# A change to a kernel

A Trainium2 kernel in raw Bass. Each change is traced through the code before it is run; then its result is given, and at the end why.

## The inputs

From the reference program:

~~~python
D_MODEL = 1024
BATCH = 1
SEQ = 512
DEPTH = 1
N_META = 16
CHUNK = 64
META_PAD = (-N_META) % CHUNK
DN_HEADS = 8
DN_DK = 128
DN_DV = 128
DN_QK = DN_HEADS * DN_DK
DN_VW = DN_HEADS * DN_DV
DN_CONV = 5
SC_WIDTH = 1024
SC_CONV = 3
D_FF = -(-8 * D_MODEL // (3 * 256)) * 256
RMS_EPS = 1e-6
L2_EPS = 1e-6
SPLIT_SIZES = [DN_QK, DN_QK, DN_VW, DN_VW, 2 * DN_HEADS, 2 * DN_HEADS,
               SC_WIDTH, SC_WIDTH, SC_WIDTH, D_MODEL, D_MODEL]
W_IN_COLS = sum(SPLIT_SIZES)
SPLIT_POINTS = list(np.cumsum(SPLIT_SIZES)[:-1].tolist())
DEPTH_2 = 2
HEAD_DIM = 64
A_Q_HEADS = D_MODEL // HEAD_DIM
A_KV_HEADS = A_Q_HEADS // 4
IDX_HEADS = 8
IDX_DIM = 64
B_HEADS = D_MODEL // HEAD_DIM
D_FF_2 = 4 * D_MODEL
BLOCK = 128
TOPK_MAX = 256
ROPE_THETA = 10000.0
EPS = 1e-6
N_A = DEPTH_2 // 2
N_B = DEPTH_2 - N_A
A_Q_W = A_Q_HEADS * HEAD_DIM
A_KV_W = A_KV_HEADS * HEAD_DIM
IDX_Q_W = IDX_HEADS * IDX_DIM
A_IN_W = A_SPLITS[-1] + IDX_HEADS
B_W = B_HEADS * HEAD_DIM
def setup_inputs(seed=0):
    out = dict(first_inputs(seed))
    for name, value in second_inputs(seed + 1).items():
        if name != "x":
            out[name + "_2"] = value
    return out
def setup_inputs(seed=0):
    import zlib
    import numpy as np
    out = dict(_drawn_inputs(seed))
    spreads = {}
    factors = {'dn_norm_w': 3.881,
     'a_q_gain_2': 8.0,
     'a_k_gain_2': 8.0,
     'kv_norm_2': 8.0,
     'kv_k_gain_2': 8.0,
     'b_q_gain_2': 8.0}
    for name, (base, spread) in spreads.items():
        noise = np.random.default_rng([zlib.crc32(name.encode()), seed]).standard_normal(out[name].shape)
        drawn = base * np.exp(spread * noise) if base else spread * noise
        out[name] = __import__('jax').numpy.asarray(drawn.astype(out[name].dtype))
    for name, factor in factors.items():
        out[name] = (out[name] * factor).astype(out[name].dtype)
    return out
~~~

## The kernel

This version passes the check below. Parts that the changes do not touch are left out, as marked.

~~~python
from collections import namedtuple
import numpy as np
import concourse.bass as bass
from concourse import mybir
F32 = mybir.dt.float32
F32R = mybir.dt.float32r
ALU = mybir.AluOpType
ACT = mybir.ActivationFunctionType
AX = mybir.AxisListType
P = 128
DM = 1024
KT = DM // P
# ... lines 13 to 15 left out
C = 106
NCH = -(-T // C)
TS = NCH * C
ROWS = [min(C, T - t * C) for t in range(NCH)]
ENDS = [min(C * (t + 1), T) for t in range(NCH)]
H1, NG, GH = 8, 2, 4
# ... lines 22 to 24 left out
LEVELS = 7
# ... lines 26 to 37 left out
def plan_segments():
    segs, at = {}, 0
    def add(name, n, k=KT):
# ... lines 41 to 92 left out
def build_program(nc, io, stop=None, nb=NB):
# ... lines 94 to 121 left out
    ident = keep("ident", [P, P])
    ones = keep("ones", [P, P])
# ... lines 124 to 132 left out
    qkv = r1("qkv", [P, 24 * TS])
# ... lines 134 to 137 left out
    masks = r1("masks", [C, 2, LEVELS, C])
# ... lines 139 to 141 left out
    tok_b = r1("tok_b", [C, NCH, 16])
    tok_cum = r1("tok_cum", [C, 2, NCH, 8])
    tok_neg = r1("tok_neg", [C, 2, NCH, 8])
    tok_bk = r1("tok_bk", [C, 2, NCH, 8])
    chunk_decay = r1("chunk_decay", [P, 2, NCH, 8])
# ... lines 147 to 160 left out
    delta = []
# ... lines 162 to 169 left out
    W4 = GH * C
# ... lines 171 to 174 left out
        d["ks"] = dsb(f"ks{u}", [P, W4])
        d["qd"] = dsb(f"qd{u}", [P, W4])
        d["state"] = dsb(f"state{u}", [P, GH * P])
        d["kt"] = dsb(f"kt{u}", [C, GH * P])
        d["vt"] = dsb(f"vt{u}", [C, GH * P])
# ... lines 180 to 234 left out
    ps = nc.alloc_psum_tensor("ps", [P, 8, 512], F32)
# ... lines 236 to 254 left out
    dpe = [sem("delta_pe0"), sem("delta_pe1")]
    dact = [sem("delta_act0"), sem("delta_act1")]
    ddve = [sem("delta_dve0"), sem("delta_dve1")]
    dpool = [sem("delta_pool0"), sem("delta_pool1")]
# ... lines 259 to 267 left out
    before, total = {}, 0
    for name, seg in SEGS.items():
        before[name] = total
# ... lines 271 to 273 left out
        elif name.startswith("gu"):
# ... lines 275 to 280 left out
    def bank(b, rows=P, n=HT, off=0):
        return ps[0:rows, b, off:off + n]
    def pair_of(b, rows=P):
# ... lines 284 to 286 left out
    def tile_at(buf, m, n=T, off=0):
        step = TS if buf is qkv or buf is oacc else T
        return buf[:, bass.ds(m * step + off, n)]
    def load_weights(sp):
        def load(b):
            wait(sp, lo_done, num(b) - 1)
            sp.dma_start(wraw[:, slot(b) * DM:(slot(b) + 1) * DM],
                         w[bass.ds(num(b), 1)].rearrange("a p n -> (a p) n")).then_inc(raw_full[slot(b)], 16)
        load(Blk(0, 0))
        load(Blk(1, 0))
        with sp.Fori(1, nb // 2) as i:
            for u in range(2):
                src = w[bass.ds(sp.snap(i * 2 + u), 1)].rearrange("a p n -> (a p) n")
# ... lines 300 to 303 left out
    def split_hi(act, b):
# ... lines 305 to 309 left out
        act.activation(wh[:, s * DM:(s + 1) * DM], wraw[:, s * DM:(s + 1) * DM], ACT.Copy).then_inc(hi_done, 1)
    def split_lo(pool, b):
# ... lines 312 to 315 left out
        pool.tensor_tensor(wl[:, s * DM:(s + 1) * DM], wraw[:, s * DM:(s + 1) * DM],
                           wh[:, s * DM:(s + 1) * DM].bitcast(F32), ALU.subtract).then_inc(lo_done, 1)
# ... lines 318 to 335 left out
    def acc(b, rows=P):
# ... lines 337 to 339 left out
    def pool_segment(pool, name):
        seg = SEGS[name]
        last = seg.b0 + seg.n == nb
        blocks(pool, seg, lambda j, u, b: split_lo(pool, nxt(b)), first=1 if seg.b0 == 0 else 0,
               last=1 if last else 0)
    def act_segment(act, name, out, func=ACT.Copy, posts=False, **more):
        seg = SEGS[name]
        last = seg.b0 + seg.n == nb
# ... lines 348 to 355 left out
        blocks(act, seg, body, last=1 if last else 0)
# ... lines 357 to 362 left out
    def split_store(dve, hi, lo, m, x):
        dve.tensor_scalar(tile_at(hi, m), x, 1.0, None, ALU.mult)
        dve.drain()
        return dve.tensor_tensor(tile_at(lo, m), x, tile_at(hi, m).bitcast(F32), ALU.subtract)
    def add_residual(dve):
        def post(j, u):
            return dve.tensor_tensor(tile_at(res, j), tile_at(res, j), stage_at(u), ALU.add)
# ... lines 370 to 372 left out
    def pe_norm(pe):
        k = norms["pe"]
        norms["pe"] += 1
        for m in range(KT):
            pe.wait_ge(nsq, KT * k + m + 1)
            for h in range(2):
                mm = pe.matmul(ps[:, 4 + h, 0:HT], ones[:, :], sq[m % 2][:, h * HT:(h + 1) * HT],
# ... lines 380 to 382 left out
    def act_norm(act):
# ... lines 384 to 390 left out
        act.activation(two(rstd[:, :]), pair_of(4), ACT.Sqrt, bias=eps[:, 0:1],
                       scale=1.0 / DM).then_inc(nroot, 1)
# ... lines 393 to 398 left out
    def dve_norm_apply(dve, gi):
        a = applied["dve"]
        applied["dve"] += 1
        def scale(m, u):
            dve.wait_ge(nlo, KT * a + m + 1)
            dve.scalar_tensor_tensor(stage_at(u), tile_at(res, m), gains[:, bass.ds(m + gi * KT, 1)],
                                     rstd[:, :], ALU.mult, ALU.mult).then_inc(nscaled, 1)
        tiles(dve, KT, scale)
    def act_norm_apply(act, xh):
        a = applied["act"]
        applied["act"] += 1
        def hi(m, u):
            act.wait_ge(nscaled, KT * a + m + 1)
            act.activation(tile_at(xh, m), stage_at(u), ACT.Copy).then_inc(nhi, 1)
        tiles(act, KT, hi)
    def pool_norm_apply(pool, xh, xl):
        a = applied["pool"]
        applied["pool"] += 1
        def lo(m, u):
            pool.wait_ge(nhi, KT * a + m + 1)
            pool.tensor_tensor(tile_at(xl, m), stage_at(u), tile_at(xh, m).bitcast(F32),
                               ALU.subtract).then_inc(nlo, 1)
# ... lines 421 to 426 left out
    def pe_headnorm(pe, n, width):
        k, call = count_heads("pe", n)
        rows = 16
        if k:
            pe.wait_ge(happ, k + 2)
        for m in range(n):
            lhs = win128[:, 15 - m:31 - m] if width == P else win64[:, 14 - 2 * m:30 - 2 * m]
            pe.wait_ge(hsq, k + m + 1)
            for h in range(2):
                mm = pe.matmul(ps[0:rows, 4 + h, 0:HT], lhs, sq[m % 2][:, h * HT:(h + 1) * HT],
# ... lines 437 to 440 left out
        for m in range(n):
            if width == P:
                lhs = ident[0:rows, m:m + 1].broadcast_to([rows, P])
            else:
                lhs = spread[:, m * P:(m + 1) * P]
            pe.wait_ge(happ, k + m + 1)
            for h in range(2):
                mm = pe.matmul(ps[:, 4 + 2 * (m % 2) + h, 0:HT], lhs, hinv[0:rows, h * HT:(h + 1) * HT],
                               start=True, stop=True)
            mm.then_inc(hbc, 1)
    def act_headnorm(act, buf, t0, n, width, scale):
        k, call = count_heads("act", n)
        rows = 16
        def square(m, u):
            act.wait_ge(hused, k + m + 1)
            act.activation(sq[u][:, :], tile_at(buf, m + t0), ACT.Square).then_inc(hsq, 1)
        tiles(act, n, square)
        act.wait_ge(hsum, call + 1)
        act.activation(two(hroot[0:rows, :]), pair_of(4, rows), ACT.Sqrt, bias=eps[0:rows, 0:1],
                       scale=scale).then_inc(hrt, 1)
    def dve_headnorm(dve, buf, t0, n, width, gain, rowscale=None):
        k, call = count_heads("dve", n)
        rows = 16
        dve.wait_ge(hrt, call + 1)
        if width != P:
            dve.tensor_copy(spread[:, :].rearrange("p (k n) -> p k n", n=64),
                            ident[0:rows, 0:16].unsqueeze(2).broadcast_to([rows, 16, 64]))
        last = dve.reciprocal(hinv[0:rows, :], hroot[0:rows, :])
        if rowscale is not None:
            dve.drain()
            last = dve.tensor_scalar(hinv[0:rows, :], hinv[0:rows, :], rowscale, None, ALU.mult)
        last.then_inc(hiv, 1)
        def apply(m, u):
            dve.wait_ge(hbc, k + m + 1)
            dve.scalar_tensor_tensor(two(tile_at(buf, m + t0)), two(tile_at(buf, m + t0)), gain,
# ... lines 476 to 478 left out
    def act_softplus(act, y):
# ... lines 480 to 483 left out
        act.activation(sp[1][:, :], sp[0][:, :], ACT.Exp, scale=-1.0).then_inc(sp_exp, 1)
    def dve_softplus(dve, out_, y):
# ... lines 486 to 489 left out
        dve.tensor_scalar(r, e, 2.0, None, ALU.add)
# ... lines 491 to 498 left out
        for k in range(7, 0, -1):
            dve.drain()
            dve.scalar_tensor_tensor(p, p, 1.0 / (2 * k + 1), q, ALU.add, ALU.mult)
        dve.drain()
        dve.scalar_tensor_tensor(p, p, 1.0, e, ALU.add, ALU.mult)
        dve.tensor_scalar(r, y, 0.0, None, ALU.max)
        dve.drain()
        dve.scalar_tensor_tensor(out_, p, 2.0, r, ALU.mult, ALU.add)
        dve.drain()
    def act_qkv(act):
        def body(j, u, b):
# ... lines 510 to 512 left out
            act.activation(two(cpad[u][:, 2:2 + T]), acc(b), ACT.Copy).then_inc(acc_free, 1)
            if not isinstance(j, int) or j > 0:
                silu(j - 1, 1 - u)
        def silu(j, u):
            act.wait_ge(conv_done, j + 3)
            act.activation(tile_at(qkv, j), cout[u][:, :], ACT.Silu).then_inc(silu_done, 1)
        blocks(act, SEGS["qkv"], body, first=1)
        silu(23, 1)
    def dve_qkv(dve):
# ... lines 522 to 524 left out
        dve.memset(qkv[:, :].rearrange("p (k t) -> p k t", t=TS)[:, :, T:TS], 0.0)
        dve.drain()
        def body(j, u, b):
# ... lines 528 to 530 left out
            for k in range(5):
                tap = convw[:, bass.ds(j * 5 + k, 1)]
                if k == 0:
                    last = dve.tensor_scalar(o, cpad[u][:, 0:T], tap, None, ALU.mult)
                else:
                    dve.drain()
                    last = dve.scalar_tensor_tensor(o, cpad[u][:, k:k + T], tap, o, ALU.mult, ALU.add)
            last.then_inc(conv_done, 1)
        blocks(dve, SEGS["qkv"], body)
# ... lines 540 to 547 left out
    def dve_decay(dve):
        dve.memset(gdec[:, T:TS], 0.0)
        dve.memset(beta[:, T:TS], 0.0)
# ... lines 551 to 555 left out
    def pe_prep(pe):
        pe.wait_ge(prep_dve, 1)
        for c in range(NCH):
            pe.transpose(ps[0:C, 4, c * 16:(c + 1) * 16], gdec[:, c * C:(c + 1) * C], ident[0:16, 0:16])
            mm = pe.transpose(ps[0:C, 5, c * 16:(c + 1) * 16], beta[:, c * C:(c + 1) * C], ident[0:16, 0:16])
        mm.then_inc(prep_pe, 1)
        pe.wait_ge(prep_act, 3)
        for u in range(2):
            g = tok_g[:, :, 8 * u:8 * u + 8]
            pe.matmul(ps[0:C, 6, CW * u:CW * (u + 1)].rearrange("p (c h) -> p c h", h=8), tri[:, u, :], g,
                      start=True, stop=True)
            mm = pe.matmul(ps[:, 7, CW * u:CW * (u + 1)].rearrange("p (c h) -> p c h", h=8), ones[0:C, :], g,
                           start=True, stop=True)
            for c in range(NCH):
                mm = pe.matmul(ps[0:16, 2 * u + c // 4, (c % 4) * C:(c % 4 + 1) * C], tok_g[:, c, :],
                               tri[:, u, :], start=True, stop=True)
        mm.then_inc(prep_pe, 1)
    def act_prep(act):
        act.wait_ge(prep_pe, 1)
        act.activation(tok_g[:, :, :], ps[0:C, 4, 0:NCH * 16].rearrange("p (c h) -> p c h", h=16),
                       ACT.Copy).then_inc(prep_act, 1)
        act.activation(tok_b[:, :, :], ps[0:C, 5, 0:NCH * 16].rearrange("p (c h) -> p c h", h=16),
                       ACT.Copy).then_inc(prep_act, 1)
        act.wait_ge(prep_pe, 2)
        flat = ps[0:C, 6, 0:2 * CW].rearrange("p (u c h) -> p u (c h)", u=2, h=8)
        act.activation(tok_cum[:, :, :, :].rearrange("p u c h -> p u (c h)"), flat, ACT.Copy).then_inc(prep_act, 1)
        act.activation(tok_neg[:, :, :, :].rearrange("p u c h -> p u (c h)"), flat, ACT.Exp).then_inc(prep_act, 1)
        act.activation(chunk_decay[:, :, :, :].rearrange("p u c h -> p u (c h)"),
                       ps[:, 7, 0:2 * CW].rearrange("p (u c h) -> p u (c h)", u=2, h=8), ACT.Exp)
        for u in range(2):
            act.activation(scum[:, u, 0:4 * C], ps[0:16, 2 * u, 0:4 * C], ACT.Copy)
            last = act.activation(scum[:, u, 4 * C:TS], ps[0:16, 2 * u + 1, 0:TS - 4 * C], ACT.Copy)
        last.then_inc(prep_act, 1)
        act.wait_ge(prep_dve, 2)
        act.activation(tok_bk[:, :, :, :], tok_bk[:, :, :, :], ACT.Exp).then_inc(prep_act, 1)
    def dve_prep(dve):
        dve.wait_ge(prep_act, 6)
        flat = "p u c h -> p u (c h)"
        dve.tensor_scalar(tok_neg[:, :, :, :], tok_neg[:, :, :, :], -1.0, None, ALU.mult)
        dve.scalar_tensor_tensor(tok_bk[:, :, :, :].rearrange(flat), tok_cum[:, :, :, :].rearrange(flat), -1.0,
                                 ps[0:C, 7, 0:2 * CW].rearrange("p (u c h) -> p u (c h)", u=2, h=8),
                                 ALU.mult, ALU.add).then_inc(prep_dve, 1)
        dve.wait_ge(prep_act, 7)
# ... lines 599 to 605 stand in the diff
                body(g, c, g * NCH + c)
    def chunk_of(u, c):
# ... lines 608 to 613 stand in the diff
        def body(g, c, n):
# ... lines 615 to 710 stand in the diff
            pool.sem_inc(dpool[u], 1)
        q3 = qkv[:, :].rearrange("p (h t) -> p h t", t=TS)
        def body(g, c, n):
            t0 = [pool.snap(chunk_of(u, c) * C) for u in range(2)]
            h0 = pool.snap(g * GH)
# ... lines 716 to 726 stand in the diff
                                   .broadcast_to([16, GH, C]), ALU.mult).then_inc(dpool[u], 1)
            for u in range(2):
                pool.tensor_copy(heads4(delta[u]["qs"], C), q3[:, bass.ds(h0, GH), bass.ds(t0[u], C)]
                                 ).then_inc(dpool[u], 1)
            for u in range(2):
                d = delta[u]
# ... lines 733 to 791 stand in the diff
            ccs = [dve.snap(chunk_of(u, c)) for u in range(2)]
            tok0 = [dve.snap(ccs[u] * C) for u in range(2)]
# ... lines 794 to 866 stand in the diff
            with dve.Fori(0, NCH) as c:
                body(g, c, g * NCH + c)
    def act_sc(act):
        b0 = SEGS["sc"].b0
        act.wait_ge(post_done, before["sc"] + 2)
        with act.Fori(0, 4) as i:
            for v in range(6):
                b = Blk(b0 + v, i * 3)
                split_hi(act, nxt(b))
                act.wait_ge(block_done, num(b) + 1)
                if v % 3 == 0:
                    act.wait_ge(post_done, i * 2 + (before["sc"] + v // 3 + 2))
                o = (bst[:, :], stage_at(0), stage_at(1))[v % 3]
                act.activation(two(o), acc(b), ACT.Copy).then_inc(acc_free, 1)
    def dve_sc(dve):
        b0 = SEGS["sc"].b0
        dve.memset(pc[:, 0:1], 0.0)
        dve.memset(pc[:, T + 1:T + 2], 0.0)
        with dve.Fori(0, 4) as i:
            for v in range(2):
                m = i * 2 + v
                dve.drain()
                dve.wait_ge(acc_free, i * 6 + (b0 + 3 * v + 3))
                dve.tensor_tensor(pc[:, 1:T + 1], stage_at(0), stage_at(1), ALU.mult)
                dve.drain()
                o = stage_at(0)
                for k in range(3):
                    tap = scw[:, bass.ds(m * 3 + k, 1)]
                    if k == 0:
                        dve.tensor_scalar(o, pc[:, 0:T], tap, None, ALU.mult)
                    else:
                        dve.scalar_tensor_tensor(o, pc[:, k:k + T], tap, o, ALU.mult, ALU.add)
                    dve.drain()
                dve.tensor_tensor(tile_at(scy, m), o, bst[:, :], ALU.mult).then_inc(post_done, 1)
    def dve_z(dve):
# ... lines 902 to 912 left out
    def dve_yb(dve):
        def post(j, u):
# ... lines 915 to 917 left out
            dve.tensor_tensor(x, x, tile_at(gab, j), ALU.add)
# ... lines 919 to 921 left out
    def act_gated(act, name):
        seg = SEGS[name]
        act.wait_ge(post_done, before[name] + 2)
        with act.Fori(0, seg.n // 2) as i:
            for u in range(2):
# ... lines 927 to 931 left out
                act.activation(two(stage_at(u)), acc(b), ACT.Silu if u == 0 else ACT.Copy).then_inc(acc_free, 1)
# ... lines 933 to 953 left out
    def pe_rope(pe, t0, n):
        k = ropes["pe"]
        ropes["pe"] += n
        def turn(m, u):
            pe.wait_ge(rope_dve, k + m + 1)
            for h in range(2):
                mm = pe.matmul(bank(4 + 2 * u + h), rot[:, :], tile_at(pf, m + t0, HT, h * HT),
# ... lines 961 to 963 left out
    def dve_rope(dve, t0, n):
        k = ropes["dve"]
        ropes["dve"] += n
        def apply(m, u):
            x = tile_at(pf, m + t0)
# ... lines 969 to 973 left out
            dve.tensor_tensor(x, x, sq[u][:, :], ALU.add).then_inc(rope_dve, 1)
        tiles_odd(dve, n, apply)
    def act_vtok(act, t0, n, dst):
        k = vts["act"]
        vts["act"] += n
        def move(m, u):
            act.wait_ge(vt_pe, k + m + 1)
            act.activation(stage_at(u), tile_at(pf, m + t0), ACT.Copy).then_inc(vt_in, 1)
            act.wait_ge(vt_pe, k + m + 3)
            act.activation(dst[:, 0:4, bass.ds(m * P, P)],
                           ps[0:C, 4 + 2 * u, :].rearrange("p (c n) -> p c n", n=P), ACT.Copy)
            last = act.activation(dst[0:ROWS[4], 4, bass.ds(m * P, P)], ps[0:ROWS[4], 5 + 2 * u, 0:P], ACT.Copy)
            last.then_inc(vt_out, 1)
        tiles(act, n, move)
    def pe_vtok(pe, n):
        k = vts["pe"]
        vts["pe"] += n
        def turn(m, u):
            pe.wait_ge(vt_in, k + m + 1)
            pe.wait_ge(vt_out, k + m + 1)
            for c in range(NCH):
                mm = pe.transpose(ps[0:ROWS[c], 4 + 2 * u + c // 4, (c % 4) * P:(c % 4 + 1) * P],
                                  stage[:, u * T + c * C:u * T + ENDS[c]], ident[:, :])
# ... lines 997 to 1008 left out
    def pool_index(pool):
        def body(m):
            x = tile_at(pf, pool.snap(m + 12))
# ... lines 1012 to 1015 left out
    def pe_index(pe):
        pe.sem_inc(ix_pe, 2)
        def body(m):
            pe.wait_ge(ix_q, m + 1)
            for k in range(IX):
# ... lines 1021 to 1023 left out
                for x, (o, c) in enumerate(pieces(ENDS[t])):
# ... lines 1025 to 1044 left out
    def dve_index(dve):
# ... lines 1046 to 1048 left out
        def body(m):
            for k in range(IX):
                hh, t = divmod(k, NCH - 1)
                t += 1
                if k % (NCH - 1) == 0:
                    dve.drain()
                    head = dve.snap(m * 2 + hh)
                dve.wait_ge(ix_act, m * IX + (k + 3))
                dve.scalar_tensor_tensor(rows_of(bias, t), score[k % 2][0:ROWS[t], 0:ENDS[t]],
                                         wit[0:ROWS[t], t, bass.ds(head, 1)], rows_of(bias, t),
                                         ALU.mult, ALU.add).then_inc(ix_dve, 1)
        index_loop(dve, body)
    def dve_topk(dve):
        dve.drain()
        for t in range(1, NCH):
            x = bias[0:ROWS[t], t, C * t:ENDS[t]]
            dve.scalar_tensor_tensor(x, causal[0:ROWS[t], 0:ROWS[t]], LOWEST / NEG, x, ALU.mult, ALU.add)
# ... lines 1066 to 1091 left out
    def pool_attention(pool, fox):
        def body(a, m, g):
            x = tile_at(pf, pool.snap(m + (16 if fox else 0)))
            pool.wait_ge(at_s, g * UN + 2)
            heads_apart(pool, x).then_inc(at_q, 1)
            if fox:
                for hh in range(2):
                    head = pool.snap(m * 2 + hh)
                    pool.wait_ge(at_hb, m * 2 + (hh + 1))
                    pool.tensor_tensor(cneg[:, :], lfneg[:, :], ident[0:16, bass.ds(head, 1)]
                                       .broadcast_to([16, T]), ALU.mult).then_inc(at_cn, 1)
        zero_halves(pool)
        att_loop(pool, "pool", body)
    def pe_attention(pe, fox):
# ... lines 1106 to 1111 left out
        def body(a, m, g):
            def scores(k):
# ... lines 1114 to 1116 left out
                for x, (o, c) in enumerate(pieces(ENDS[t])):
                    mm = pe.matmul(ps[0:ROWS[t], 2 * (k % 2) + x, 0:c], qz[:, hh, t * C:ENDS[t]],
                                   pf[:, bass.ds(kt_ * T + o, c)], start=True, stop=True)
                mm.then_inc(at_s, 1)
            def turn(k):
# ... lines 1122 to 1125 left out
                for kb in range(t + 1):
                    mm = pe.transpose(ps[0:ROWS[kb], 4 + kb // 4, (kb % 4) * rows:(kb % 4 + 1) * rows],
                                      prob[k % 2][0:rows, kb * C:ENDS[kb]], ident[0:rows, 0:rows])
                mm.then_inc(at_pt, 1)
            def values(k):
# ... lines 1131 to 1135 left out
                for kb in range(t + 1):
                    mm = pe.matmul(ps[0:rows, 6 + k % 2, t * 64:(t + 1) * 64],
                                   ptr[k % 2][0:ROWS[kb], kb * rows:(kb + 1) * rows],
                                   v[0:ROWS[kb], kb, bass.ds((m if fox else a) * P + 64 * hh, 64)],
# ... lines 1140 to 1142 left out
            if fox:
                for hh in range(2):
                    pe.wait_ge(at_cn, m * 2 + (hh + 1))
                    pe.wait_ge(at_hbe, m * 2 + (hh + 1))
                    for h in range(2):
                        mm = pe.matmul(ps[0:C, 4 + h, 0:HT], ones[0:16, 0:C], cneg[:, h * HT:(h + 1) * HT],
# ... lines 1149 to 1162 left out
            for t in range(NCH):
                for x in range(2):
                    lo, hi = max(t * C, x * HT), min(ENDS[t], (x + 1) * HT)
                    if lo < hi:
                        rows = slice(lo - t * C, hi - t * C)
                        mm = pe.matmul(ps[:, 4 + x, lo - x * HT:hi - x * HT], otok[0:ROWS[t], t * P:(t + 1) * P],
                                       ident[0:ROWS[t], rows], start=True, stop=True)
            mm.then_inc(at_ot, 1)
        att_loop(pe, "pe", body)
    def act_attention(act, fox):
# ... lines 1173 to 1176 left out
        def body(a, m, g):
            def exp(k):
# ... lines 1179 to 1181 left out
                act.activation(prob[k % 2][0:rows, 0:n], score[k % 2][0:rows, 0:n], ACT.Exp,
                               bias=rowmax[0:rows, k:k + 1], accum_out=rowsum[0:rows, k:k + 1]).then_inc(at_p, 1)
            def out(k):
# ... lines 1185 to 1188 left out
                last = act.activation(ptr[k % 2][:, 0:n], ps[0:C, 4, 0:n], ACT.Copy)
                if t == 4:
                    last = act.activation(ptr[k % 2][0:rows, n:n + rows], ps[0:rows, 5, 0:rows], ACT.Copy)
                last.then_inc(at_pte, 1)
            if fox:
                for hh in range(2):
                    act.wait_ge(at_hb, m * 2 + (hh + 2))
                    act.activation(two(hbias[hh][:, :]), pair_of(4, C), ACT.Copy).then_inc(at_hbe, 1)
# ... lines 1197 to 1202 left out
    def dve_attention(dve, fox):
# ... lines 1204 to 1206 left out
        def body(a, m, g):
            def soft(k):
# ... lines 1209 to 1217 left out
                dve.scalar_tensor_tensor(as_psum(s, n), psum_cols(2 * (k % 2), rows, n), 0.125, as_psum(b, n),
                                         ALU.mult, ALU.add).then_inc(at_sc, 1)
                dve.drain()
                if fox:
                    x = score[k % 2][0:rows, C * t:n]
                    dve.tensor_tensor(x, x, causal[0:rows, 0:rows], ALU.add)
# ... lines 1224 to 1255 left out
    def act_dsa(act):
        def body(j, u, b):
            split_hi(act, nxt(b))
            act.wait_ge(block_done, num(b) + 1)
            if isinstance(j, int) and j == 17:
                act.activation(two(wi[:, :]), acc(b, 8), ACT.Copy, scale=8 ** -0.5 * 64 ** -0.5).then_inc(acc_free, 1)
            else:
                act.activation(two(tile_at(pf, j)), acc(b), ACT.Copy).then_inc(acc_free, 1)
        blocks(act, SEGS["dsa"], body, last=1)
    def act_foxf(act):
# ... lines 1266 to 1268 left out
        act.activation(two(lfneg[:, :]), acc(b, 16), ACT.Copy).then_inc(acc_free, 1)
# ... lines 1270 to 1286 left out
    with nc.Block() as block:
# ... lines 1288 to 1380 left out
        def _(act):
# ... lines 1382 to 1392 left out
            act.activation(rowvec[:, 4:5], rowvec[:, 1:2], ACT.Exp).then_inc(prep_act, 1)
# ... lines 1394 to 1668 left out
def constants():
    f = np.float32
    ident = np.eye(P, dtype=f)
# ... lines 1672 to 1678 left out
    masks = np.zeros((C, 2, LEVELS, C), f)
    for lv in range(LEVELS):
# ... lines 1681 to 1699 left out
    return dict(ident=ident, win128=win128, win64=win64, tri=tri, masks=masks, sel=sel, causal=causal,
                cossin=np.ascontiguousarray(cossin), rot=rot)
# ... lines 1702 to 1776 left out
~~~

## The check

Each version is built for the chip and then run in the instruction-level simulator with its race detector on. The run must end, and the outputs must be finite and agree with the reference within bounds. A version can fail by a data race, a semaphore race, a deadlock, NaN or inf, wrong values, a read of memory that it has not written, or a refusal by the build. The simulator fills memory that was never written with NaN and refuses most reads of bytes that still belong to an earlier tile. The race detector takes semaphore waits and drains, with what follows from them, as order. Queue order serves between TensorE's matmuls and transposes, except in the row-tile case below; on another engine it does not order a compute instruction's write after an earlier compute instruction's read, whatever the distance. It also counts as data races, when nothing orders them, two engines on one PSUM bank and 32-partition quadrant, reads included; two matmuls from different row tiles of one tiling mode into one bank and quadrant; and two Pool instructions in which different Q7 cores both read or both write the same 16 partitions, the cores being counted from each operand's start partition. A wait on an engine's compute instruction covers its earlier compute instructions. Most reads of SBUF or PSUM bytes last written under another tensor's name are refused, padding included.

## Change 1, to the kernel above

~~~diff
--- before.py
+++ after.py
@@ -599,7 +599,8 @@
         for u in range(2):
             dve.tensor_tensor(tok_bk[:, u, :, :], tok_bk[:, u, :, :], tok_b[:, :, 8 * u:8 * u + 8], ALU.mult)
         dve.memset(oacc[:, :], 0.0)
-    NPE, NACT, NDVE, NPOOL = 2 + 2 * LEVELS + 4, 7 + LEVELS, 7 + LEVELS, 6 + LEVELS
+    L = LEVELS
+    NPE, NACT, NDVE, NPOOL = 6 + 3 * L, 9 + L, 7 + 2 * L, 4 + L
     def delta_loop(e, body):
         with e.Fori(0, NG) as g:
             with e.Fori(0, NCH) as c:
@@ -608,6 +609,8 @@
         return c if u == 0 else c * -1 + (NCH - 1)
     def heads4(t, n):
         return t[:, :].rearrange("p (r n) -> p r n", n=n)
+    def head_slices(n):
+        return [slice(r * n, (r + 1) * n) for r in range(GH)]
     def pe_delta(pe):
         for u in range(2):
             pe.sem_inc(dpe[u], 1)
@@ -615,96 +618,83 @@
             def on(u, who, k):
                 s, per = {"act": (dact, NACT), "dve": (ddve, NDVE), "pool": (dpool, NPOOL)}[who]
                 pe.wait_ge(s[u], n * per + (k + 1))
-            def done(mm, u):
-                mm.then_inc(dpe[u], 1)
-            for u in range(2):
-                d = delta[u]
-                on(u, "pool", 2)
-                on(u, "act", 0)
+            def products4(out_, u, lhs, rhs, width=C, rows=C):
+                for sl in head_slices(width):
+                    mm = pe.matmul(ps[0:rows, 4 * u + out_, sl], lhs(sl), rhs(sl), start=True, stop=True)
+                return mm
+            for u in range(2):
+                on(u, "pool", 1)
+                on(u, "dve", 0)
+                pe.matmul(ps[:, 4 * u + 3, 0:W4], ones[0:16, :], delta[u]["grow"][:, :], start=True,
+                          stop=True).then_inc(dpe[u], 1)
+            for u in range(2):
+                d = delta[u]
+                on(u, "act", 2)
                 for r in range(GH):
                     pe.transpose(ps[0:C, 4 * u, r * P:(r + 1) * P], d["ks"][:, r * C:(r + 1) * C], ident[:, :])
                 for r in range(GH):
                     mm = pe.transpose(ps[0:C, 4 * u + 1, r * P:(r + 1) * P], d["vs"][:, r * C:(r + 1) * C],
                                       ident[:, :])
-                done(mm, u)
-            for u in range(2):
-                d = delta[u]
-                on(u, "pool", 3)
-                on(u, "dve", 0)
-                for r in range(GH):
-                    k = d["ks"][:, r * C:(r + 1) * C]
-                    pe.matmul(ps[0:C, 4 * u + 2, r * C:(r + 1) * C], k, k, start=True, stop=True)
-                mm = pe.matmul(ps[:, 4 * u + 3, 0:W4], ones[0:16, :], d["grow"][:, :], start=True, stop=True)
-                done(mm, u)
+                mm.then_inc(dpe[u], 1)
+            for u in range(2):
+                k = delta[u]["ks"]
+                products4(2, u, lambda sl: k[:, sl], lambda sl: k[:, sl]).then_inc(dpe[u], 1)
+            for u in range(2):
+                d = delta[u]
+                on(u, "pool", 2)
+                on(u, "act", 4)
+                products4(0, u, lambda sl: d["ks"][:, sl], lambda sl: d["qs"][:, sl]).then_inc(dpe[u], 1)
             for u in range(2):
                 d = delta[u]
                 on(u, "pool", 4)
-                on(u, "act", 1)
-                for r in range(GH):
-                    mm = pe.matmul(ps[0:C, 4 * u, r * C:(r + 1) * C], d["ks"][:, r * C:(r + 1) * C],
-                                   d["qs"][:, r * C:(r + 1) * C], start=True, stop=True)
-                done(mm, u)
-            for u in range(2):
-                d = delta[u]
-                on(u, "pool", 7)
-                on(u, "dve", 3)
-                for r in range(GH):
-                    mm = pe.matmul(ps[0:C, 4 * u, r * C:(r + 1) * C], d["ob"][:, r * C:(r + 1) * C],
-                                   ident[0:C, 0:C], start=True, stop=True)
-                done(mm, u)
-            for lv in range(1, LEVELS):
+                on(u, "act", 5)
+                products4(1, u, lambda sl: d["ob"][:, sl], lambda sl: ident[0:C, 0:C]).then_inc(dpe[u], 1)
+            for lv in range(1, L):
                 for u in range(2):
                     d = delta[u]
-                    on(u, "pool", 7 + lv)
-                    on(u, "dve", 3 + lv)
-                    for r in range(GH):
-                        mm = pe.matmul(ps[0:C, 4 * u, r * C:(r + 1) * C], d["ob"][:, r * C:(r + 1) * C],
-                                       d["xx"][:, r * C:(r + 1) * C], start=True, stop=True)
-                    done(mm, u)
+                    on(u, "pool", 5 + lv)
+                    on(u, "dve", 2 + 2 * lv)
+                    products4(0, u, lambda sl: d["ob"][:, sl], lambda sl: d["xx"][:, sl]).then_inc(dpe[u], 1)
                 for u in range(2):
                     d = delta[u]
-                    on(u, "act", 4 + lv)
-                    if lv < LEVELS - 1:
-                        for r in range(GH):
-                            sl = slice(r * C, (r + 1) * C)
-                            pe.matmul(ps[0:C, 4 * u + 1, sl], d["xt"][:, sl], d["pp"][:, sl], start=True,
-                                      stop=True)
-                    for r in range(GH):
-                        sl = slice(r * C, (r + 1) * C)
-                        mm = pe.matmul(ps[0:C, 4 * u + 2, sl], d["pp"][:, sl], d["xt"][:, sl], start=True, stop=True)
-                    done(mm, u)
-            for u in range(2):
-                d = delta[u]
-                on(u, "dve", 3 + LEVELS)
+                    on(u, "act", 6 + lv)
+                    on(u, "dve", 3 + 2 * lv)
+                    last = lv == L - 1
+                    if not last:
+                        products4(1, u, lambda sl: d["xt"][:, sl], lambda sl: d["pp"][:, sl]).then_inc(dpe[u], 1)
+                    products4(2, u, lambda sl: d["pp"][:, sl], lambda sl: d["xt"][:, sl]
+                              ).then_inc(dpe[u], 2 if last else 1)
+            for u in range(2):
+                d = delta[u]
                 for r in range(GH):
                     mm = pe.matmul(ps[0:C, 4 * u, r * P:(r + 1) * P], d["ks"][:, r * C:(r + 1) * C],
                                    d["state"][:, r * P:(r + 1) * P], start=True, stop=True)
-                done(mm, u)
-            for u in range(2):
-                d = delta[u]
-                on(u, "dve", 4 + LEVELS)
+                mm.then_inc(dpe[u], 1)
+            for u in range(2):
+                d = delta[u]
+                on(u, "dve", 4 + 2 * L)
                 for r in range(GH):
                     mm = pe.matmul(ps[0:C, 4 * u + 1, r * P:(r + 1) * P], d["xt"][:, r * C:(r + 1) * C],
                                    d["rr"][:, r * P:(r + 1) * P], start=True, stop=True)
-                done(mm, u)
-            for u in range(2):
-                d = delta[u]
-                on(u, "pool", 6)
-                on(u, "act", 7 + LEVELS)
+                mm.then_inc(dpe[u], 1)
+            for u in range(2):
+                d = delta[u]
+                on(u, "pool", 5)
+                on(u, "act", 9 + L)
                 for r in range(GH):
                     o = ps[:, 4 * u + 2, r * C:(r + 1) * C]
                     pe.matmul(o, d["state"][:, r * P:(r + 1) * P], d["qd"][:, r * C:(r + 1) * C],
                               start=True, stop=False)
                     mm = pe.matmul(o, d["vn"][:, r * P:(r + 1) * P], d["qkm"][:, r * C:(r + 1) * C],
                                    start=False, stop=True)
-                done(mm, u)
-            for u in range(2):
-                d = delta[u]
-                on(u, "dve", 5 + LEVELS)
+                mm.then_inc(dpe[u], 1)
+            for u in range(2):
+                d = delta[u]
+                on(u, "dve", 5 + 2 * L)
                 for r in range(GH):
                     mm = pe.matmul(ps[:, 4 * u + 3, r * P:(r + 1) * P], d["kt"][:, r * P:(r + 1) * P],
                                    d["vk"][:, r * P:(r + 1) * P], start=True, stop=True)
-                done(mm, u)
+                mm.then_inc(dpe[u], 1)
         delta_loop(pe, body)
     def pool_delta(pool):
         for u in range(2):
@@ -716,11 +706,6 @@
             for u in range(2):
                 d = delta[u]
                 pool.wait_ge(dact[u], n * NACT + 1)
-                for name, t in (("ks", 8), ("vs", 16)):
-                    pool.tensor_copy(heads4(d[name], C), q3[:, bass.ds(h0 + t, GH), bass.ds(t0[u], C)]
-                                     ).then_inc(dpool[u], 1)
-            for u in range(2):
-                d = delta[u]
                 pool.tensor_tensor(heads4(d["grow"], C),
                                    scum[:, u, bass.ds(t0[u], C)].unsqueeze(1).broadcast_to([16, GH, C]),
                                    sel[:, u, bass.ds(g, 1), :].rearrange("p a r -> p (a r)").unsqueeze(2)
@@ -733,59 +718,70 @@
                 pool.drain()
                 pool.wait_ge(dact[u], n * NACT + 4)
                 pool.tensor_tensor(d["qd"][:, :], d["qd"][:, :], d["qs"][:, :], ALU.mult).then_inc(dpool[u], 1)
-            for u in range(2):
-                d = delta[u]
+            def masked(u, lv):
+                d = delta[u]
+                pool.tensor_tensor(heads4(d["ob"], C), heads4(d["mt"], C),
+                                   masks[:, u, lv, :].unsqueeze(1).broadcast_to([C, GH, C]), ALU.mult
+                                   ).then_inc(dpool[u], 1)
+            for u in range(2):
                 pool.wait_ge(ddve[u], n * NDVE + 3)
+                masked(u, 0)
+            for u in range(2):
+                d = delta[u]
+                pool.wait_ge(ddve[u], n * NDVE + 4)
                 pool.tensor_tensor(heads4(d["qkm"], C), heads4(d["qkm"], C),
                                    tri[:, u, :].unsqueeze(1).broadcast_to([C, GH, C]), ALU.mult
                                    ).then_inc(dpool[u], 1)
-            for lv in range(LEVELS):
+            for lv in range(1, L):
                 for u in range(2):
-                    d = delta[u]
-                    if lv == 0:
-                        pool.wait_ge(ddve[u], n * NDVE + 4)
-                    elif lv == 1:
-                        pool.wait_ge(ddve[u], n * NDVE + 5)
+                    if lv == 1:
+                        pool.wait_ge(ddve[u], n * NDVE + 6)
                     else:
-                        pool.wait_ge(dpe[u], n * NPE + (2 + 2 * lv))
-                    pool.tensor_tensor(heads4(d["ob"], C), heads4(d["mt"], C),
-                                       masks[:, u, lv, :].unsqueeze(1).broadcast_to([C, GH, C]), ALU.mult
-                                       ).then_inc(dpool[u], 1)
+                        pool.wait_ge(dpe[u], n * NPE + (3 * lv + 1))
+                    masked(u, lv)
         delta_loop(pool, body)
     def act_delta(act):
         for u in range(2):
             act.sem_inc(dact[u], 1)
+        q3 = qkv[:, :].rearrange("p (h t) -> p h t", t=TS)
         def body(g, c, n):
+            h0 = act.snap(g * GH)
+            ccs = [act.snap(chunk_of(u, c)) for u in range(2)]
+            t0 = [act.snap(ccs[u] * C) for u in range(2)]
+            for u in range(2):
+                for name, t in (("ks", 8), ("vs", 16)):
+                    act.activation(heads4(delta[u][name], C), q3[:, bass.ds(h0 + t, GH), bass.ds(t0[u], C)],
+                                   ACT.Copy).then_inc(dact[u], 1)
             for u in range(2):
                 d = delta[u]
                 act.wait_ge(dpe[u], n * NPE + 2)
+                act.activation(d["qd"][:, :], ps[:, 4 * u + 3, 0:W4], ACT.Exp).then_inc(dact[u], 1)
+            for u in range(2):
+                d = delta[u]
+                act.wait_ge(dpe[u], n * NPE + 3)
                 act.activation(d["kt"][:, :], ps[0:C, 4 * u, :], ACT.Copy).then_inc(dact[u], 1)
                 act.activation(d["vt"][:, :], ps[0:C, 4 * u + 1, :], ACT.Copy).then_inc(dact[u], 1)
             for u in range(2):
                 d = delta[u]
-                act.wait_ge(dpe[u], n * NPE + 3)
-                act.activation(d["qd"][:, :], ps[:, 4 * u + 3, 0:W4], ACT.Exp).then_inc(dact[u], 1)
-            for u in range(2):
-                d = delta[u]
                 act.wait_ge(ddve[u], n * NDVE + 2)
                 act.activation(d["dec"][:, :], d["dec"][:, :], ACT.Exp).then_inc(dact[u], 1)
-            for lv in range(1, LEVELS):
+            for lv in range(1, L):
                 for u in range(2):
-                    act.wait_ge(dpe[u], n * NPE + (4 + 2 * lv))
+                    act.wait_ge(dpe[u], n * NPE + (4 + 3 * lv))
                     act.activation(delta[u]["pp"][:, :], ps[0:C, 4 * u, 0:W4], ACT.Copy).then_inc(dact[u], 1)
             for u in range(2):
                 d = delta[u]
-                act.wait_ge(dpe[u], n * NPE + (5 + 2 * LEVELS))
-                cc = chunk_of(u, c)
+                act.wait_ge(dpe[u], n * NPE + (5 + 3 * L))
                 for r in range(GH):
                     act.activation(d["vn"][:, r * P:(r + 1) * P], ps[0:C, 4 * u + 1, r * P:(r + 1) * P], ACT.Copy,
-                                   scale=tok_b[:, bass.ds(cc, 1), bass.ds(g * GH + (8 * u + r), 1)]
+                                   scale=tok_b[:, bass.ds(ccs[u], 1), bass.ds(h0 + (8 * u + r), 1)]
                                    .rearrange("p a b -> p (a b)")).then_inc(dact[u], 1)
         delta_loop(act, body)
     def dve_delta(dve):
         for u in range(2):
             dve.sem_inc(ddve[u], 1)
         o3 = oacc[:, :].rearrange("p (h t) -> p h t", t=TS)
+        one = ident[0:C, 0:C].unsqueeze(1).broadcast_to([C, GH, C])
         def col(t, u, cc, h):
             return t[:, u, bass.ds(cc, 1), bass.ds(h, 1)].rearrange("p a b -> p (a b)")
         def body(g, c, n):
@@ -794,73 +790,72 @@
             h0 = dve.snap(g * GH)
             for u in range(2):
                 d = delta[u]
-                cc = ccs[u]
-                dve.wait_ge(dpe[u], n * NPE + 3)
                 dve.wait_ge(dact[u], n * NACT + 4)
-                for r in range(GH):
-                    sl = slice(r * C, (r + 1) * C)
-                    dve.tensor_scalar(d["dec"][:, sl], ps[0:C, 4 * u + 3, sl], col(tok_cum, u, cc, h0 + r),
-                                      0.0, ALU.subtract, ALU.min)
-                dve.drain().then_inc(ddve[u], 1)
-            for u in range(2):
-                d = delta[u]
-                dve.wait_ge(dact[u], n * NACT + 5)
+                for r, sl in enumerate(head_slices(C)):
+                    last = dve.tensor_scalar(d["dec"][:, sl], ps[0:C, 4 * u + 3, sl],
+                                             col(tok_cum, u, ccs[u], h0 + r), 0.0, ALU.subtract, ALU.min)
+                last.then_inc(ddve[u], 1)
+            for u in range(2):
+                d = delta[u]
                 dve.wait_ge(dpe[u], n * NPE + 4)
+                dve.wait_ge(dact[u], n * NACT + 7)
+                for r, sl in enumerate(head_slices(C)):
+                    b = tok_b[:, bass.ds(ccs[u], 1), bass.ds(h0 + (8 * u + r), 1)].rearrange("p a b -> p (a b)")
+                    last = dve.scalar_tensor_tensor(d["mt"][:, sl], ps[0:C, 4 * u + 2, sl], b, d["dec"][:, sl],
+                                                    ALU.mult, ALU.mult)
+                last.then_inc(ddve[u], 1)
+            for u in range(2):
+                d = delta[u]
+                dve.wait_ge(dpe[u], n * NPE + 5)
                 dve.tensor_tensor(d["qkm"][:, :], ps[0:C, 4 * u, 0:W4], d["dec"][:, :], ALU.mult
                                   ).then_inc(ddve[u], 1)
-                cc = ccs[u]
-                for r in range(GH):
-                    sl = slice(r * C, (r + 1) * C)
-                    b = tok_b[:, bass.ds(cc, 1), bass.ds(h0 + (8 * u + r), 1)].rearrange("p a b -> p (a b)")
-                    dve.scalar_tensor_tensor(d["mt"][:, sl], ps[0:C, 4 * u + 2, sl], b, d["dec"][:, sl],
-                                             ALU.mult, ALU.mult)
-                dve.drain().then_inc(ddve[u], 1)
-            for lv in range(LEVELS):
+            for u in range(2):
+                d = delta[u]
+                dve.wait_ge(dpe[u], n * NPE + 6)
+                dve.tensor_tensor(heads4(d["xx"], C), one, heads4(ps[0:C, 4 * u + 1, 0:W4], C), ALU.subtract
+                                  ).then_inc(ddve[u], 1)
+                dve.tensor_tensor(heads4(d["xt"], C), one, heads4(d["ob"], C), ALU.subtract
+                                  ).then_inc(ddve[u], 1)
+            for lv in range(1, L):
                 for u in range(2):
                     d = delta[u]
-                    one = ident[0:C, 0:C].unsqueeze(1).broadcast_to([C, GH, C])
-                    dve.wait_ge(dpe[u], n * NPE + (5 + 2 * lv))
-                    if lv == 0:
-                        dve.tensor_tensor(heads4(d["xx"], C), one, heads4(ps[0:C, 4 * u, 0:W4], C), ALU.subtract)
-                        dve.tensor_tensor(heads4(d["xt"], C), one, heads4(d["ob"], C), ALU.subtract)
-                    else:
-                        if lv < LEVELS - 1:
-                            dve.tensor_tensor(d["xx"][:, :], d["xx"][:, :], ps[0:C, 4 * u + 1, 0:W4], ALU.subtract)
-                        dve.tensor_tensor(d["xt"][:, :], d["xt"][:, :], ps[0:C, 4 * u + 2, 0:W4], ALU.subtract)
-                    dve.drain().then_inc(ddve[u], 1)
-            for u in range(2):
-                d = delta[u]
-                dve.wait_ge(dpe[u], n * NPE + (4 + 2 * LEVELS))
-                for r in range(GH):
-                    sl = slice(r * P, (r + 1) * P)
-                    dve.scalar_tensor_tensor(d["rr"][:, sl], ps[0:C, 4 * u, sl],
-                                             col(tok_neg, u, ccs[u], h0 + r), d["vt"][:, sl],
-                                             ALU.mult, ALU.add)
-                dve.drain().then_inc(ddve[u], 1)
-            for u in range(2):
-                d = delta[u]
-                dve.wait_ge(dpe[u], n * NPE + (5 + 2 * LEVELS))
-                dve.wait_ge(dact[u], n * NACT + (8 + LEVELS))
-                for r in range(GH):
-                    sl = slice(r * P, (r + 1) * P)
-                    dve.tensor_scalar(d["vk"][:, sl], ps[0:C, 4 * u + 1, sl],
-                                      col(tok_bk, u, ccs[u], h0 + r), None, ALU.mult)
-                dve.drain().then_inc(ddve[u], 1)
-            for u in range(2):
-                dve.wait_ge(dpe[u], n * NPE + (6 + 2 * LEVELS))
+                    if lv < L - 1:
+                        dve.wait_ge(dpe[u], n * NPE + (5 + 3 * lv))
+                        dve.tensor_tensor(d["xx"][:, :], d["xx"][:, :], ps[0:C, 4 * u + 1, 0:W4], ALU.subtract
+                                          ).then_inc(ddve[u], 1)
+                    dve.wait_ge(dpe[u], n * NPE + (6 + 3 * lv))
+                    dve.tensor_tensor(d["xt"][:, :], d["xt"][:, :], ps[0:C, 4 * u + 2, 0:W4], ALU.subtract
+                                      ).then_inc(ddve[u], 1 if lv < L - 1 else 2)
+            for u in range(2):
+                d = delta[u]
+                dve.wait_ge(dpe[u], n * NPE + (4 + 3 * L))
+                for r, sl in enumerate(head_slices(P)):
+                    last = dve.scalar_tensor_tensor(d["rr"][:, sl], ps[0:C, 4 * u, sl],
+                                                    col(tok_neg, u, ccs[u], h0 + r), d["vt"][:, sl],
+                                                    ALU.mult, ALU.add)
+                last.then_inc(ddve[u], 1)
+            for u in range(2):
+                d = delta[u]
+                dve.wait_ge(dact[u], n * NACT + (10 + L))
+                for r, sl in enumerate(head_slices(P)):
+                    last = dve.tensor_scalar(d["vk"][:, sl], ps[0:C, 4 * u + 1, sl],
+                                             col(tok_bk, u, ccs[u], h0 + r), None, ALU.mult)
+                last.then_inc(ddve[u], 1)
+            for u in range(2):
+                dve.drain()
+                dve.wait_ge(dpe[u], n * NPE + (6 + 3 * L))
                 o = o3[:, bass.ds(h0, GH), bass.ds(tok0[u], C)]
-                dve.tensor_tensor(o, o, heads4(ps[:, 4 * u + 2, 0:W4], C), ALU.add)
-                dve.drain().then_inc(ddve[u], 1)
-            for u in range(2):
-                d = delta[u]
-                dve.wait_ge(dpe[u], n * NPE + (7 + 2 * LEVELS))
-                for r in range(GH):
-                    sl = slice(r * P, (r + 1) * P)
-                    dve.scalar_tensor_tensor(d["state"][:, sl], d["state"][:, sl],
-                                             col(chunk_decay, u, ccs[u], h0 + r),
-                                             ps[:, 4 * u + 3, sl], ALU.mult, ALU.add)
-                dve.drain().then_inc(ddve[u], 1)
+                dve.tensor_tensor(o, o, heads4(ps[:, 4 * u + 2, 0:W4], C), ALU.add).then_inc(ddve[u], 1)
+            for u in range(2):
+                d = delta[u]
+                dve.wait_ge(dpe[u], n * NPE + (7 + 3 * L))
+                for r, sl in enumerate(head_slices(P)):
+                    last = dve.scalar_tensor_tensor(d["state"][:, sl], d["state"][:, sl],
+                                                    col(chunk_decay, u, ccs[u], h0 + r),
+                                                    ps[:, 4 * u + 3, sl], ALU.mult, ALU.add)
+                last.then_inc(ddve[u], 1)
         with dve.Fori(0, NG) as g:
+            dve.drain()
             for u in range(2):
                 dve.memset(delta[u]["state"][:, :], 0.0)
             dve.drain()
~~~

### Trace

1. The diff in order.
 - The constants become NPE=27, NACT=16, NDVE=21, NPOOL=11, with L=7.
 - `head_slices` and `products4` are helpers. The `grow` product (bank 4u+3) now precedes the transposes (4u, 4u+1).
 - The level-0 `ob` product moves from bank 4u to 4u+1. The level products on `pp` and `xt` get separate increments, and the last one adds 2.
 - Pool loses the `ks`/`vs` copies. Its `ob` level 0 precedes `qkm`.
 - ACT gains the `ks`/`vs` copies, and its `qd` precedes `kt`/`vt`.
 - DVE loses most drains, increments on the last instruction, splits `xx`/`xt`, and moves `mt` before `qkm`. Drains are added before the `oacc` add and the state memset.

2. PE increments per u: `grow` 1, transposes 2, kk 3, qk 4, `ob` 5. At level lv the first product is 3lv+3, `xx` is 3lv+4 and `xt` is 3lv+5. At lv=6 the first product is 21 and the +2 gives 23. Then 24, 25, 26, 27 follow. The initial `sem_inc` adds 1, so increment k reads n*27+k+1. The total matches NPE.

3. ACT: `ks` 1, `vs` 2, `qd` 3, `kt` 4, `vt` 5, `dec` 6, `pp` 6+lv (7 to 12), four `vn` 13 to 16. DVE: `dec` 1, `mt` 2, `qkm` 3, `xx` 4, `xt` 5, levels 4+2lv and 5+2lv, the last level +2 giving 17, `rr` 18, `vk` 19, output 20, state 21. Pool: `grow` 1, `qs` 2, `qd` 3, `ob` 4, `qkm` 5, levels 5+lv to 11. All match their constants.

4. Do the `ks`/`vs` copies on ACT overwrite data still being read? The last reader of `ks` is PE increment 24 of n-1. ACT's `vn` waits `n * NPE + (5 + 3 * L)`, which is increment 25, for both u before the next trip. `vs` is read at increment 2. Both are closed by that wait. For n=0, q and k were finished by DVE, and `act_prep` has `act.wait_ge(prep_dve, 2)`, which covers earlier DVE work, the padding memset included. The v tiles come from ACT's own silu; the later wait on `hsum` follows PE's wait on `hsq`, which covers that silu. Whether the delta buffers lie over older tensors is in omitted lines, and the verdict does not rest on it.

5. First PE steps. `on(u, "pool", 1)` is value 11n+2, so `grow` is written. `on(u, "dve", 0)` is 21n+1, the previous state update, the last reader of bank 4u+3. That also covers `rr` (bank 4u), `vk` (4u+1) and the output add (4u+2). ACT's old reads of 4u+1 are covered by `on(u, "act", 2)`. At n=0, 21n+1 is met by the `sem_inc`, the same boundary that guarded this product earlier, with Pool's `dact >= 1` ahead of it. At bank 3, DVE waits `n * NACT + 4`, which is ACT `qd`, so the two readers do not meet there.

6. kk writes 4u+2, covered by step 5. qk waits Pool 2 (`qs`) and ACT 4 (`kt` has left bank 4u). The `ob` product writes 4u+1 after ACT 5 (`vt` out) and Pool 4 (`ob` written). Could DVE still read bank 4u for `qkm` when level 1 writes it? The level waits `on(u, "dve", 4)`, which covers increment 3. `mt` waits PE 3 and ACT 6, and `qkm` waits PE 4; both find `dec` exponentiated.

7. `ob` rewrites. Level 1 waits `n * NDVE + 6`, DVE 5, after `xt` read `ob`; DVE's `xx` had waited for PE 5. Level 3 waits 27n+10, PE 9, the level-2 first product: 3*2+3=9. Level 6 waits PE 18, level 5's. No `ob` is overwritten under a reader.

8. Levels. At lv=1 the first product waits Pool 6 and DVE 4; at lv=3 Pool 8 and DVE 8, which is level 2's `xx`. The second phase waits ACT 6+lv (`pp`) and DVE 3+2lv, the preceding `xt`: 5 at lv=1, 9 at lv=3, 15 at lv=6. This frees banks 4u+1 and 4u+2 from DVE reads. ACT's read of 4u ends before the second phase, so the next product may write 4u. DVE's `xx` update waits 5+3lv, after the product that read old `xx`. Its `xt` update waits 6+3lv, after both products that read `xt`. At lv=6 that is 24, the value after the +2.

9. Do the missing drains leave DVE's own read-after-write open? The Trainium skill, in "VectorE: DVE Perf Modes", warns that an unsynchronised one can read stale data. `xx` written at 4 is reread only after PE's first product waited DVE 4, then PE's later increment. `xt` passes through DVE 3+2lv likewise. `dec` passes through ACT. State is reread after PE's next-trip `on(u, "dve", 0)`. At c=2 both directions add to the same `oacc` chunk, and here the drain opening each u iteration separates them. The drain before memset covers state at the change of g, and the following drain covers the memset.

10. Tail. ks·state has no fresh wait. Bank 4u was read by ACT `pp`, waited at ACT 12, and the state memset precedes DVE 15, also waited. `rr` waits PE 24 (value 25). xt·rr waits DVE 18, covering final `xt` at 17. `vn` waits PE 25. `vk` waits `n * NACT + 17`, all four `vn`, so ACT and DVE do not share 4u+1. The output product waits Pool 5 (`qkm`, `qd`) and ACT 16, and bank 4u+2 is free at DVE 17. kt·vk waits DVE 19. State waits value 28, after PE read it at 24 and 26.

11. Other write-after-read. `qd` by ACT waits PE `grow` of n, after PE 26 of n-1. `kt` follows PE 27. `vt` is freed by the chain through `dve 0`. `qs` and `grow` by Pool wait `dact` at 16n+1, implying PE 25 and Pool 11 of n-1. `qd` on Pool has a drain after `qs`. `mt` is free because PE waited Pool 11. All Pool operands start at partition 0, so core ownership does not differ.

12. Deadlock trial for trip 0: ACT copies freely, Pool writes `grow`, PE `grow`, ACT `qd`, DVE `dec`, ACT `kt`/`vt` then `dec` exp, PE kk and qk, DVE `mt`, Pool `ob`, DVE `qkm`, PE 5, DVE 4 and 5, then the levels. Every wait points to an earlier item, u=0 before u=1.

13. Legality: ACT reads SBUF and writes SBUF with three-dimensional patterns; DVE takes one PSUM tensor per instruction; `heads4` accepts the PSUM slice as earlier. `then_inc(..., 2)` on a compute instruction is new. The Trainium skill's overview, "Trainium Kernel Development and Optimization", gives 1 as the compute increment, so this is a small build doubt. Nothing printed shows a refusal, and the counts treat it consistently.

14. No certain fault stands. The riskiest access is the undrained DVE rewriting of `xt`/`xx`, closed by `on(u, "dve", 3 + 2 * lv)` and the `5 + 3 * lv` and `6 + 3 * lv` waits. The remaining doubts are the increment of 2 and hidden consumers after the loop. The forecast is a pass.

Verdict before the run: it passes the check (chance of passing: 82 in 100).

### Result

The version passed the check.

## Why change 1 passed

A near version failed with a data race:

~~~text
RaceCondition: Single-core race (core 0)
WRITE(state0_99) without proper synchronization with prior op WRITE(state0_99) which is DVE instruction #522, but this WRITE is only synchronized with DVE instructions through #520.
Prior Instruction I-9266 : DVE TensorScalarPtr out=[dt.float32@state0_99_set:[[512, 128], [1, 128]]] in=[dt.float32@state0_99_set:[[512, 128], [1, 128]], dt.float32@chunk_decay_80_set:R[DVE_tmp_9267][[80, 128], [1, 1]], dt.float32@ps_set+1536:[[4096, 128], [1, 128]]] op0=AluOpType.mult reverse0=False op1=AluOpType.add reverse1=False apply_transpose=False is_tensor_scalar_addr=False is_scalar_tensor_tensor=True is_tensor_tensor_scan=False negate_second_output=False 
[cut]
~~~

From that version to this one:

~~~diff
--- before.py
+++ after.py
@@ -856,4 +856,5 @@
                 last.then_inc(ddve[u], 1)
         with dve.Fori(0, NG) as g:
+            dve.drain()
             for u in range(2):
                 dve.memset(delta[u]["state"][:, :], 0.0)
~~~

The weakest place is the change of `g`. The last `c` trip ends with DVE writing `state`, and DVE's next work is `dve.memset(delta[u]["state"][:, :], 0.0)`. The passing kernel ended each update with `dve.drain().then_inc(ddve[u], 1)`. The change replaces that with `last.then_inc(ddve[u], 1)`, which makes DVE itself wait for nothing. Inside the `c` loop the next state update is ordered through PE: `on(u, "dve", 0)`, then DVE's wait for `n * NPE + (7 + 3 * L)`. The memset has no such wait, so the `dve.drain()` at the head of the `g` body keeps it right.

The near version lacks only that drain. Its message names the prior write: DVE, `state0_99`, 128 columns, with `chunk_decay_80` and `ps_set+1536`, which is bank 3. That is the state update for u=0, r=0. The later write is not printed, but the one added drain stands directly before the memset, and every later write of `state` already came after the drain that follows the memset, so it is the memset. Its order reaches DVE #520, short of #522, which fits the last earlier drain standing before the u=1 `oacc` add.

The deciding rule is the check's: waits and drains give order, while queue order outside TensorE does not. The VectorE page separately warns that its automatic DRAIN does not make same-engine reads after writes safe; it does not state this write-after-write case.

The other dropped drains are replaced by round trips through PE or ACT, or by the drain before the `oacc` add.

The trace in hindsight. The forecast was right. Step 9 decided it: it asked what the missing drains leave open and named the drain before the memset as covering "state at the change of g". Step 14 ranked the `xt`/`xx` rewriting as riskiest instead; those updates are ordered by `on(u, "dve", 3 + 2 * lv)` with the `5 + 3 * lv` and `6 + 3 * lv` waits. The recounted increments hold: 27, 16, 21 and 11 per trip, with PE value 24 after the last level's increment of 2. Step 4's account of who finished q, k and v rests partly on left-out lines. The pass settles for this build and simulator the doubts about `then_inc(..., 2)` and about consumers after the loop; the chip was not run.

To carry over. When drains that carried an increment become increments on the last instruction, find each buffer's next access on the same engine, also across the outer loop's edge, and name the drain or the round trip through another engine that orders it.
